# A change to a kernel

A Trainium2 kernel in Tile. Each change is traced through the code before it is run; then its result is given, and at the end why.

## The inputs

From the reference program:

~~~python
D_MODEL = 1024
BATCH = 1
SEQ = 1024
DEPTH = 1
GRID_W = 64
CTX_LEN = 256
N_BRANCH = 3
D_BR = D_MODEL // 2
HY_ORDER = 2
HY_BANDS = 16
HY_POS_DIM = 1 + 2 * HY_BANDS
HY_FILTER_HID = 64
HY_DECAY_SLOW = 3.07
HY_DECAY_FAST = 15.35
FN_GROUPS = 4
FN_GROUP_W = D_BR // FN_GROUPS
ML_HEADS = 4
ML_HD = D_BR // ML_HEADS
ML_CHUNK = 128
ML_FGATE_LO = 3.0
ML_FGATE_HI = 6.0
P_HY = 3 * D_BR
P_FN = D_BR
P_ML = 4 * D_BR
P_MLG = 4 * ML_HEADS
P_GATE = N_BRANCH * D_MODEL
OFF_FN = P_HY
OFF_ML = OFF_FN + P_FN
OFF_MLG = OFF_ML + P_ML
OFF_GATE = OFF_MLG + P_MLG
P_TOT = OFF_GATE + P_GATE
MOE_GROUPS = 4
MOE_PER_GROUP = 4
MOE_EXPERTS = MOE_GROUPS * MOE_PER_GROUP
MOE_TOPK = 2
EXPERT_HID = D_MODEL // 4
EPS = 1e-6
kernel_name = "hybrid_hyena_fnet_mlstm_hmoe_dit"
~~~

The reference program's inputs, by name, type and shape:

~~~text
x: float32 [1, 1024, 1024]
c: float32 [1, 1024]
ctx: float32 [1, 256, 1024]
c_ctx: float32 [1024]
ada_w: float32 [1, 1024, 6144]
ada_b: float32 [1, 6144]
norm1_w: float32 [1, 1024]
norm2_w: float32 [1, 1024]
w_in: float32 [1, 1024, 7184]
b_in: float32 [1, 7184]
hy_conv_w: float32 [1, 3, 3, 1536]
hy_conv_b: float32 [1, 1536]
hy_f_w1: float32 [1, 33, 64]
hy_f_b1: float32 [1, 64]
hy_f_w2: float32 [1, 64, 64]
hy_f_b2: float32 [1, 64]
hy_f_w3: float32 [1, 64, 2048]
hy_f_freq: float32 [1, 64]
hy_decay: float32 [1, 2, 2, 512]
hy_skip: float32 [1, 2, 512]
ml_conv_w: float32 [1, 3, 3, 1024]
ml_conv_b: float32 [1, 1024]
ml_norm_w: float32 [1, 512]
w_branch: float32 [1, 3, 512, 1024]
w_out: float32 [1, 1024, 1024]
moe_rg_w: float32 [1, 1024, 4]
moe_rg_b: float32 [1, 4]
moe_re_w: float32 [1, 1024, 16]
moe_re_b: float32 [1, 16]
moe_w_gate: float32 [1, 16, 1024, 256]
moe_w_up: float32 [1, 16, 1024, 256]
moe_w_down: float32 [1, 16, 256, 1024]
norm_f_w: float32 [1024]
~~~

## The kernel

This version passes the check below. Parts that the changes do not touch are left out, as marked.

~~~python
from contextlib import ExitStack
import numpy as np
import concourse.bass as bass
import concourse.tile as tile
from concourse import mybir
F32 = mybir.dt.float32
F32R = mybir.dt.float32r
I32 = mybir.dt.int32
AF = mybir.ActivationFunctionType
ALU = mybir.AluOpType
PSUM = bass.MemoryType.PSUM
DRAM = bass.MemoryType.DRAM
D = 1024
# ... lines 14 to 17 left out
LC = 256
EPS = 1e-6
NE = 16
LATE = 3
ORDER = [e for e in range(NE) if e not in (7, 11, 15)] + [7, 11, 15]
CAP = 224
HALF = CAP // 2
OVF = -(-(L - CAP) // 128)
ESTR = CAP + 128 * OVF
NOV = max(min(k * OVF, (2 * L - k * (CAP - 127)) // 128) for k in range(1, NE + 1))
def _constants():
# ... lines 29 to 39 left out
    nf = np.concatenate([n[:256], [256], 512 - n[1:256]])
# ... lines 41 to 55 left out
    def rows(m):
# ... lines 57 to 82 left out
    A = {}
# ... lines 84 to 134 left out
class Prog:
    def __init__(self, tc, A, out, dbg=None):
        self.tc, self.nc, self.A, self.out, self.dbg = tc, tc.nc, A, out, dbg or {}
# ... lines 138 to 141 left out
    def close(self, name):
        p, _ = self.pools.pop(name)
        p.__exit__(None, None, None)
    def t(self, pool, tag, bufs, dt=F32, shape=(128, 1024)):
        self.n += 1
        return self.pools[pool][1].tile(list(shape), dt, name=f"{tag}_{self.n}", tag=tag, bufs=bufs)
    def const(self, shape, dt=F32, name="c", pool="cp"):
        self.n += 1
        return self.pools[pool][1].tile(list(shape), dt, name=f"{name}_{self.n}", tag=f"{name}_{self.n}")
    def dram(self, shape, dt=F32, name="d"):
        self.n += 1
        return self.dp.tile(list(shape), dt, name=f"{name}_{self.n}", tag=f"{name}_{self.n}")
    PSB = {"gp": 2, "q": 4, "pb": 1, "acc": 6, "ph": 8}
    def ps(self, tag="pb", shape=(128, 1024)):
        self.n += 1
        pool = self.pg if tag == "gp" else self.pp
        return pool.tile(list(shape), F32, name=f"{tag}_{self.n}", tag=tag, bufs=self.PSB[tag])
# ... lines 159 to 170 left out
    def split(self, hi, lo, src, eng="v"):
        nc = self.nc
        self.copied = nc.scalar.copy(hi, src)
        return (nc.vector if eng == "v" else nc.gpsimd).tensor_sub(lo, src, hi.bitcast(F32))
    def load(self, pool, tag, bufs, src, shape=(128, 1024)):
# ... lines 176 to 178 left out
    def parts(self, pool, tag, bufs, src, eng="v"):
        hi, lo = (self.t(pool, tag + x, bufs, F32R, src.shape) for x in "hl")
# ... lines 181 to 184 left out
        mm(ps, lh, rh, start=start, stop=False)
        mm(ps, lh, rl, start=False, stop=False)
        mm(ps, ll, rh, start=False, stop=stop)
# ... lines 188 to 208 left out
    def load_const(self, key, eng=None, bc=None, name=None):
        a = self.A[key]
        shape = [128, a.shape[-1]] if bc else list(a.shape)
        t = self.const(shape, F32, name or key)
        (eng or self.nc.sync).dma_start(t, a.broadcast_to(shape) if bc else a)
        return t
    def stage_consts(self):
        nc = self.nc
        self.cvec = self.load_const("cvec")
        self.ada_b = self.load_const("ada_b")
        self.n1 = self.load_const("norm1")
        self.n2 = self.load_const("norm2")
# ... lines 221 to 228 stand in the diff
        nc.gpsimd.memset(self.eps, EPS)
    def stage_start(self):
        nc = self.nc
        self.pool("T")
        self.pool("TC", "right")
        self.pool("P")
        self.pool("F1", "right")
        self.cs = self.const([128, 8, 4], F32, "cs")
        nc.gpsimd.memset(self.cs, 0.0)
        cs = self.cs[:, :, 0:2]
        nc.scalar.activation(cs, self.cvec, AF.Silu)
        self.csr = self.const([128, 8, 4], F32R, "csr")
        self.split(self.csr[:, :, 0:2], self.csr[:, :, 2:4], cs)
        nc.scalar.activation(self.const([128, 1], F32, "se"), self.eps, AF.Sqrt)
        self.modc = self.const([128, 48], F32, "modc")
# ... lines 244 to 263 left out
    def ada_first(self):
# ... lines 265 to 269 left out
        self.sc, self.sh = self.const([128, 8, 2], F32, "sc"), self.const([128, 8, 2], F32, "sh")
        self.norm_in()
        self.hT = {"l": []}
        for g in range(4):
            p = self.ps("q", (128, 512))[:4]
            for i in range(4):
# ... lines 276 to 278 left out
                for j in range(2):
                    kk = 2 * i + j
# ... lines 281 to 284 left out
            row = self.t("F1", "ft", 8, F32, (4, 512))
# ... lines 286 to 296 left out
            for k in ks:
                t = self.xs[k]
                self.modulate(t, k, 0)
                hi, lo = self.t("T", "ht", 18, F32R), self.t("T", "ht", 18, F32R)
# ... lines 301 to 304 left out
    def ctx_in(self):
        nc = self.nc
        sh = (128, 4, LC)
# ... lines 308 to 312 left out
        p = self.ps("pb", (128, LC))
# ... lines 314 to 352 left out
    def norm_in(self):
# ... lines 354 to 371 left out
        p = self.ps("pb")
        for a in (0, 512):
            nc.tensor.matmul(p[:, a:a + 512], self.ones, dg[:, a:a + 512], start=True, stop=True)
        rb = self.t("F1", "ft", 8)
# ... lines 376 to 383 left out
        A = self.A
# ... lines 385 to 421 left out
            p = self.ps("pb")
# ... lines 423 to 432 left out
    def filt_fold(self):
        nc = self.nc
        A = self.A
# ... lines 436 to 438 left out
        pn = self.ps("pb", (128, 8))
        for o in range(2):
# ... lines 441 to 448 left out
            for i in range(4):
                hs = []
                for nt in (i, i + 4):
                    p = self.ps("pb", (128, 2, 512))
# ... lines 453 to 457 left out
                    nc.scalar.activation(e, dec.rearrange("p (d c) -> p d c", d=2), AF.Exp,
                                         scale=self.negt[:, nt:nt + 1])
# ... lines 460 to 463 left out
                    hf = h.rearrange("p d c -> p (d c)")
# ... lines 465 to 496 left out
    def filt_spectra(self):
        nc = self.nc
        A = self.A
        self.Kd = self.dram([4, 4, 128, 2, 512], name="Kd")
        self.Kl = self.dram([1, 2, 512], name="Kl")
        for kind in range(4):
            kd, row = {}, {}
# ... lines 504 to 518 left out
                p = self.ps("pb", (128, 2, 512))
# ... lines 520 to 527 left out
            for fb in (0, 2, 3, 1):
# ... lines 529 to 533 left out
                mh, ml = self.parts("F2", "fm", 2, self.load("F2", "fm", 1, src, (128, n, 128)), "g")
                k0 = 2 if kind < 2 and fb > 1 else 0
                p = self.ps("pb", (128, 2, 512))
# ... lines 537 to 540 left out
                kk = self.t("F2", "kk", 1, F32, (128, 2, 512))
# ... lines 542 to 601 left out
        A = self.A
# ... lines 603 to 622 left out
        for _ in range(NG):
# ... lines 624 to 626 left out
        for which, n in (("l", L), ("c", LC)):
# ... lines 628 to 740 left out
    def conv_in(self, src, half, tiles=None):
# ... lines 742 to 757 left out
        sh = (128, 2, 256)
# ... lines 759 to 774 left out
    def conv_fwd(self, ut, o, half, par, fb):
# ... lines 776 to 780 left out
        kk = self.t("C", "kk", 3, F32, (128, 2, 256))
        for im in range(2):
            nc.sync.dma_start(kk[:, im, :], self.Kd[2 * par + im, fb, :, o, cc])
            mh, ml = self.mat("f", par, im, fb)
# ... lines 785 to 801 left out
    def conv_inv(self, acc, y, o, half, par, fb):
# ... lines 803 to 806 left out
        for g in range(2):
            mh, ml = self.mat("i", par, g, fb)
# ... lines 809 to 874 left out
    def stage_conv(self):
# ... lines 876 to 882 left out
        ut, last, acc = {0: self.ut0}, [], {}
        for fb in (1, 2, 3):
            self.mat("f", 0, 0, fb)
        first = self.copied, self.lower
# ... lines 887 to 907 left out
        for _ in self.conv_out(acc[3], srcs[1], 1, 1, dsts[1]):
# ... lines 909 to 916 left out
    def stage_fnet(self):
        nc = self.nc
        A = self.A
        self.pool("N", "right")
        ch = self.t("N", "chm", 1, F32, (128, 256))
# ... lines 922 to 932 left out
        for g in range(4):
# ... lines 934 to 947 left out
            p = self.ps("pb", (128, 2, 2, 2, 128))
# ... lines 949 to 953 left out
            q = self.ps("pb", (128, 2, 512))
# ... lines 955 to 957 left out
            p = self.ps("pb", (128, 2, 512))
            for im in range(2):
                for i in range(2):
# ... lines 961 to 963 left out
                    for k in range(2):
                        mh, ml = mats[im, k]
# ... lines 966 to 976 left out
            o1 = self.t("N", "o1", 2, F32, (128, 512))
            nc.scalar.mul(o1, p[:, 1, :], s)
            y = self.t("N", "y", 2)
            for h in range(2):
                e, o = p[:, 0, 256 * h:256 * h + 256], o1[:, 256 * h:256 * h + 256]
                nc.vector.scalar_tensor_tensor(y[:, h:512:2], e, s, o, op0=ALU.mult, op1=ALU.add)
                lo = 1 - h
# ... lines 984 to 995 left out
        nc.vector.tensor_scalar(yi, x.bitcast(I32), 1, None, op0=ALU.logical_shift_right)
        nc.vector.tensor_scalar(yi, yi, -1.0, float(0x5F3759DF), op0=ALU.mult, op1=ALU.add)
        for _ in range(3):
# ... lines 999 to 1019 left out
        for which, n in (("c", LC), ("l", L)):
# ... lines 1021 to 1060 left out
                p = self.ps("pb", (128, nch, 36))
# ... lines 1062 to 1082 left out
    def stage_mlstm(self):
        nc = self.nc
        A = self.A
# ... lines 1086 to 1090 left out
        for d in range(2):
# ... lines 1092 to 1094 left out
            nc.gpsimd.affine_select(m, m, pattern=[[sgn, 128]], channel_multiplier=-sgn, base=0,
                                    compare_op=ALU.is_ge, fill=1e30)
# ... lines 1097 to 1100 left out
        for h in range(4):
            hs = slice(128 * h, 128 * h + 128)
# ... lines 1103 to 1113 left out
            p = self.ps("pb", (128, 8, 128))
# ... lines 1115 to 1117 left out
            p = self.ps("pb", (128, 2, 128))
# ... lines 1119 to 1124 left out
            for step in range(9):
                for d in range(2):
# ... lines 1127 to 1130 left out
                    p = self.ps("pb", (128, 130))
                    nc.tensor.matmul(p[:, :129], kn[:, c, :], vs[:, :129], start=True, stop=True)
                    if step == 0:
                        dst = self.t("M", f"s0{d}", 1, F32, (128, 130))
                        nc.vector.tensor_copy(dst[:, :129], p[:, :129])
                    else:
                        nxt = step - 1 if d == 0 else 8 - step
                        dst = st[d][:, nxt, :]
# ... lines 1139 to 1141 left out
            sT = self.ps("pb", (128, 8, 128))
# ... lines 1143 to 1158 left out
                    p = self.ps("pb", (128, 2, 512))
# ... lines 1160 to 1182 left out
            rs = self.rsqrt("M", "nwt", ss, 8)
# ... lines 1184 to 1186 left out
            p = self.ps("pb", (128, 8, 128))
# ... lines 1188 to 1198 left out
    def stage_merge(self):
        nc = self.nc
        A = self.A
# ... lines 1202 to 1208 left out
        for n, br in enumerate((2, 1, 0)):
            yh, yl = [], []
            for ct in range(4):
                h, l = self.parts("G", "y", 5, self.load("GA", "y", 2, self.yd[br, ct]))
                yh.append(h), yl.append(l)
            for d in range(8):
                mh, ml = self.parts("GA", "m", 3, self.load("GA", "m", 2, A["w_br"][br, d], (128, 4, 128)), "g")
                g = self.t("GT", "g", 3)
                nc.sync.dma_start(g, self.gd[br, d])
                p = self.ps("pb")
                acc = self.acc[d // 4][:, d % 4, :]
                for a in (0, 512):
                    for k in range(4):
                        self.mm3(p[:, a:a + 512], mh[:, k, :], ml[:, k, :], yh[k][:, a:a + 512], yl[k][:, a:a + 512],
# ... lines 1223 to 1228 left out
                if n == 1:
                    self.wo.append(self.parts("WO", "w", 8, self.load("GT", "w", 2, A["w_out"][d])))
        self.close("GT")
        self.close("G")
        self.close("GA")
    def stage_out(self):
        nc = self.nc
        A = self.A
        self.h2d = self.dram([L, D], name="h2d")
# ... lines 1238 to 1251 stand in the diff
        nc.sync.dma_start(rw, A["r_w"])
        self.wsel = cs([128, 16], "wsel")
# ... lines 1254 to 1281 stand in the diff
        prep, rstd, sel = {}, {}, {}
        def job(e):
            i = ORDER.index(e)
            k = i - NE + LATE
            extra = {} if k < 0 else dict(out=lambda h: self.oidx[:HALF, 2 * k + h:2 * k + h + 1],
                                                late=lambda h: self.yl[k * CAP + HALF * h:k * CAP + HALF * h + HALF, :])
            return dict(extra, pool="E", w=("X", "x", 8) if i % 2 else ("EW", "w", 6), n=HALF, halves=2, last=e == ORDER[-1],
                        idx=lambda h: self.idx[:, NE * h + e:NE * h + e + 1],
                        wgu=lambda i: A["w_gu"][e, i].rearrange("p k h -> p (k h)"),
                        wdn=lambda k: A["w_dn"][e, :, k, :],
                        dst=lambda h: self.sidx[:HALF, NE * h + e:NE * h + e + 1])
        jobs = [job(e) for e in ORDER]
        self.jobs = jobs
        self.exp_fetch(jobs[0])
        def split_m(t):
            s = slice(128 * t, 128 * t + 128)
            prep[t] = []
            for k in (0, 4):
                mh, ml = self.t("OM", "mh", 4, F32R, (128, 4, 128)), self.t("OM", "ml", 4, F32R, (128, 4, 128))
                nc.scalar.mul(mh, acc[k // 4][:, :, s], 0.5)
                nc.vector.scalar_tensor_tensor(ml, acc[k // 4][:, :, s], 0.5, mh.bitcast(F32), op0=ALU.mult,
                                               op1=ALU.subtract)
                prep[t].append((mh, ml))
        def product(t, q):
            a = 512 * q
            p = self.ps("ph", (128, 512))
            for k in range(8):
                mh, ml = prep[t][k // 4]
# ... lines 1310 to 1312 left out
            if q == 0:
                hs[t] = self.t("O", "h", 2)
                ss[t] = self.t("O", "ss", 2, F32, (128, 2))
                hT[t] = []
            h = hs[t][:, a:a + 512]
# ... lines 1318 to 1321 left out
        def transpose(t, q):
            x = self.x1[t][:, 512 * q:512 * q + 512]
            p = self.ps("ph", (128, 4, 128))
            for k in range(4):
                nc.tensor.transpose(p[:, k, :], x[:, 128 * k:128 * k + 128], self.ident)
            hT[t].append(self.t("O", "hT", 2, F32, (128, 4, 128)))
            nc.scalar.copy(hT[t][q], p)
            h = hs[t][:, 512 * q:512 * q + 512]
            nc.scalar.activation(h, x, AF.Square, accum_out=ss[t][:, q:q + 1])
            nc.gpsimd.tensor_mul(h, x, sc2[:, 512 * q:512 * q + 512])
            if q == 0:
                nc.vector.tensor_scalar(ss[t][:, 0:1], ss[t][:, 0:1], 1.0 / D, EPS, op0=ALU.mult, op1=ALU.add)
        def logits(t):
            p = self.ps("ph", (128, 20))
            for k in range(8):
                nc.tensor.matmul(p, hT[t][k // 4][:, k % 4, :], rw[:, k, :], start=k == 0, stop=k == 7)
# ... lines 1338 to 1344 stand in the diff
            nc.gpsimd.tensor_add(h, h, sh2)
            nc.sync.dma_start(self.h2d[128 * t:128 * t + 128, :], h)
        hs, ss, hT = {}, {}, {}
        split_m(0), split_m(1)
        for t in range(9):
            if t < 8:
                product(t, 0)
            if t == 0:
                q = self.ps("ph", (128, 20))
                for k in range(8):
                    nc.tensor.matmul(q, self.ones, rs[:, k, :], start=k == 0, stop=k == 7)
                nc.vector.tensor_add(rb, rb, q)
# ... lines 1357 to 1363 left out
                if t + 2 < 8:
                    split_m(t + 2)
            if t:
                self.rank(t - 1, sel[t - 1], tri, tok)
        self.psum("moe")
        self.close("O")
# ... lines 1370 to 1432 stand in the diff
        j["rows"] = []
        for h in range(j["halves"]):
            x = self.t(pool, "xg", 4, F32, (n, D))
            nc.gpsimd.indirect_dma_start(out=x, out_offset=None, in_=self.h2d,
                                         in_offset=bass.IndirectOffsetOnAxis(ap=j["idx"](h), axis=0))
            j["rows"].append(x)
    def take(self, out, src, ix, **kw):
        self.nc.gpsimd.indirect_dma_start(out=out, out_offset=None, in_=src,
                                          in_offset=bass.IndirectOffsetOnAxis(ap=ix, axis=0), **kw)
    def put(self, out, ix, src, **kw):
        return self.nc.gpsimd.indirect_dma_start(out=out, out_offset=bass.IndirectOffsetOnAxis(ap=ix, axis=0), in_=src,
                                          in_offset=None, **kw)
    def exp_gate(self, j, e):
        w = [self.t("E", "wt", 4, F32, (HALF, NE)) for _ in range(2)]
        for h in range(2):
            self.take(w[h], self.wd, j["idx"](h))
        j["weight"] = lambda h: w[h][:, e:e + 1]
    def exp_fetch(self, j):
        j["m"] = [self.load(*j["w"], j["wgu"](i) if i < 4 else j["wdn"](i - 4)) for i in range(6)]
    def exp_weights(self, j):
        pool = j["pool"]
        j["gu"], j["dn"], j["pins"] = [], [], []
        for i, m in enumerate(j["m"]):
            tag, bufs = ("g", 5) if i < 4 or i == 5 and j["last"] else ("d", 3)
            mh, ml = (self.t(pool, tag + x, bufs, F32R, m.shape) for x in "hl")
            lo = self.split(mh, ml, m, "g" if i % 2 else "v")
            j["pins"].append((self.copied, lo))
            j["gu" if i < 4 else "dn"].append((mh, ml))
    def exp_rows(self, j):
        nc = self.nc
        pool, n, halves = j["pool"], j["n"], j["halves"]
        w = halves * n
        xh, xl = self.t(pool, "xh", 2, F32R, (128, 8, w)), self.t(pool, "xl", 2, F32R, (128, 8, w))
        for q in range(2):
            p = self.ps("pb", (128, 2, 512))
            for k in range(4):
                for h in range(halves):
                    o = (k % 2) * w + h * n
                    kk = 4 * q + k
                    nc.tensor.transpose(p[:, k // 2, o:o + n], j["rows"][h][:, 128 * kk:128 * kk + 128],
                                        self.ident[:n, :n])
            src = p[:, :, :2 * w]
            hv = xh[:, 4 * q:4 * q + 4, :].rearrange("p (a b) n -> p a (b n)", a=2)
            lv = xl[:, 4 * q:4 * q + 4, :].rearrange("p (a b) n -> p a (b n)", a=2)
            self.split(hv, lv, src)
        j["x"] = xh, xl
    def exp_up(self, j, between=None):
        nc = self.nc
        pool, w = j["pool"], j["n"] * j["halves"]
        xh, xl = j["x"]
        p = self.ps("pb", (128, 2, 512))
        for hb in range(4):
            if hb == 2 and between:
                between()
            o = p[:, hb // 2, (hb % 2) * w:(hb % 2) * w + w]
            gh, gl = j["gu"][hb]
            for k in range(8):
                c = slice(128 * k, 128 * k + 128)
                self.mm3(o, gh[:, c], gl[:, c], xh[:, k, :], xl[:, k, :], k == 0, k == 7)
# ... lines 1492 to 1494 left out
        ah, al = self.t(pool, "ah", 2, F32R, (128, 2 * w)), self.t(pool, "al", 2, F32R, (128, 2 * w))
        j["al"] = self.split(ah, al, a)
        j["a"] = ah, al
    def exp_down(self, j):
        nc = self.nc
        pool, n, w = j["pool"], j["n"], j["n"] * j["halves"]
        ah, al = j["a"]
        j["y"] = []
        for h in range(j["halves"]):
            p = self.ps("pb", (128, 2, 512))
            for k in range(2):
                for b in range(2):
                    s = slice(k * w + h * n, k * w + h * n + n)
                    c = slice(512 * b, 512 * b + 512)
                    self.mm3(p[:n, b, :], ah[:, s], al[:, s], j["dn"][k][0][:, c], j["dn"][k][1][:, c], k == 0, k == 1)
            y = self.t(*j["tags"][h])[:n] if "tags" in j else self.t(pool, "y", 2, F32, (n, D))
            nc.vector.scalar_tensor_tensor(y, p[:n].rearrange("p a b -> p (a b)"), j["weight"](h), self.mod5[:n],
                                           op0=ALU.mult, op1=ALU.mult)
            j["y"].append(y)
            if "late" in j:
                if "tags" not in j:
                    nc.sync.dma_start(j["late"](h), y)
                nc.vector.tensor_add(j["sum"][h], j["sum"][h], y)
            else:
                self.put(self.sum, j["dst"](h), y, compute_op=ALU.add)
    def stage_experts(self):
        nc = self.nc
# ... lines 1522 to 1527 stand in the diff
        self.scattered, self.rest_out, self.in_loop = [], [], False
        with self.tc.issue_after(self.last.ins):
            self.exp_weights(jobs[0])
        with self.tc.high_priority():
            self.exp_load(jobs[0])
            self.exp_load(jobs[1])
        self.exp_fetch(jobs[1])
        self.exp_rows(jobs[0])
        for e in range(NE):
            if e + 2 < NE:
                self.exp_load(jobs[e + 2])
                self.exp_fetch(jobs[e + 2])
            between = {0: lambda: self.exp_rows(jobs[1]), NE - 3: lambda: self.exp_down(jobs[NE - 4]),
                       NE - 2: lambda: self.exp_down(jobs[NE - 3])}.get(e)
            self.exp_up(jobs[e], between)
            if e + 1 < NE:
                self.exp_weights(jobs[e + 1])
            if e == 0:
                with self.tc.issue_after(self.last.ins):
                    self.stage_weights()
            self.exp_gate(jobs[e], ORDER[e])
            if e == NE - 2:
                with self.tc.issue_after(jobs[-1]["pins"][3][1].ins):
                    self.late_load(jobs[-2], "X", "x", 8)
                    self.late_load(jobs[-1], "X", "x", 8)
                self.rest_norm(jobs[-1]["pins"][2][0], jobs[-2]["silu"], jobs[-2]["al"])
            if e == NE - 1:
                with self.tc.issue_after(jobs[e]["silu"].ins), self.tc.issue_after(jobs[e]["al"].ins):
                    self.late(jobs[-3], "gg")
                jobs[-2]["tags"] = (("X", "x", 8),) * 2
            if e and not between:
                self.exp_down(jobs[e - 1])
            if e + 2 < NE:
                self.exp_rows(jobs[e + 2])
            if e == 2:
                with self.tc.issue_after(self.last.ins):
                    self.stage_slots()
            if 4 <= e < 12:
                t = e - 4
                ix = self.t("E", "ix", 2, I32, (128, 2))
                with self.tc.issue_after(jobs[e]["al"].ins):
                    nc.vector.tensor_copy(ix, self.slot[:, 2 * t:2 * t + 2])
                if t == 0:
                    nc.vector.tensor_scalar(self.tok, self.tok, -float(L), None, op0=ALU.add)
                for k in range(2):
                    nc.gpsimd.indirect_dma_start(out=self.table[2 * (t % 2) + k],
                                                 out_offset=bass.IndirectOffsetOnAxis(ap=ix[:, k:k + 1], axis=0),
                                                 in_=self.tok[:, t:t + 1], in_offset=None)
            if e == NE - LATE:
                self.rest_load()
                self.late_load(jobs[-3], "E", "xg", 4)
                self.scratch = self.t("E", "sq", 1)
        self.late(jobs[-2])
        jobs[-1]["tags"] = ("EW", "w", 6), ("EW", "w", 6)
        self.exp_down(jobs[-1])
        self.late(jobs[-1])
        self.close("E")
    def rest_load(self):
        self.xr = []
        for t in range(8):
            x = self.t(*(("X", "x", 8) if t < 2 else ("EW", "w", 6) if t < 7 else ("E", "xg", 4)))
            self.nc.sync.dma_start(x, self.sum[128 * t:128 * t + 128, :])
            self.xr.append(x)
    def rest_norm(self, act, act2, dve):
        nc = self.nc
        ss = self.t("V", "ss", 1, F32, (128, 8))
        for a, i in ((0, act), (4, act2)):
            with self.tc.issue_after(i.ins):
                for t in range(a, a + 4):
                    nc.scalar.activation(self.scratch, self.xr[t], AF.Square, accum_out=ss[:, t:t + 1])
        with self.tc.issue_after(dve.ins):
# ... lines 1599 to 1608 left out
    def late(self, j, eng="vv"):
        for h in range(2):
            last = self.late_norm("E", HALF, j["sum"][h], self.scratch[:HALF], eng[h])
# ... lines 1612 to 1614 left out
    def late_load(self, j, *tag):
        j["sum"] = []
        for h in range(2):
            x = self.t(*tag, F32, (128 if tag[0] == "X" else HALF, D))[:HALF]
            self.take(x, self.sum, j["idx"](h))
            j["sum"].append(x)
    def late_norm(self, pool, n, x, o, eng="v"):
# ... lines 1622 to 1624 left out
        nc.scalar.activation(r, r, AF.Sqrt, bias=self.eps[:n], scale=1.0 / D)
        nc.vector.reciprocal(r, r)
        if eng == "v":
            return nc.vector.scalar_tensor_tensor(x, x, r, self.nf[:n], op0=ALU.mult, op1=ALU.mult)
        nc.scalar.activation(x, x, AF.Copy, scale=r)
        return nc.gpsimd.tensor_mul(x, x, self.nf[:n])
    def late_out(self, x, idx):
        i = self.put(self.out, idx, x)
        replaced = self.scattered if self.in_loop else self.rest_out
        for before in () if self.in_loop else self.scattered:
            self.tc.declare_no_dep(i.ins, before.ins, reason="other rows")
        for before in replaced:
            self.tc.add_manual_dep(i.ins, before.ins.name,
                                   mybir.DependencyInfo(mybir.DependencyClass.Sync, mybir.DependencyReason.DATA),
                                   reason="the rows that these replace")
        if not self.in_loop:
            self.scattered.append(i)
    def stage_weights(self):
        nc = self.nc
        v = nc.vector
# ... lines 1645 to 1654 stand in the diff
        v.reciprocal(w2[:, :, 0], se)
        v.tensor_mul(w2[:, :, 1], w2[:, :, 0], z)
        j, d = s("oht", (128, 16, 16)), s("dense", (128, 8, 16))
        v.tensor_mul(j, self.ohs, self.wsel.unsqueeze(2).to_broadcast([128, 16, 16]))
        j = j.rearrange("p (t k) e -> p t k e", k=2)
        v.tensor_add(d, j[:, :, 0, :], j[:, :, 1, :])
# ... lines 1661 to 1667 stand in the diff
        nc.gpsimd.iota(ii, pattern=[[0, 1]], base=0, channel_multiplier=1)
        v.tensor_copy(ic, ii)
        self.ic = ic
        no = s("no", (128, 2 * NE))
        for h in range(2):
            x, r = s(f"rank{h}", (128, 1)), s(f"behind{h}", (128, 1))
            v.tensor_scalar(x, ic, float(HALF * h), None, op0=ALU.add)
            v.tensor_scalar(r, ic, float(HALF * h + L), None, op0=ALU.add)
            v.tensor_scalar(no[:, NE * h:NE * h + NE], n, x, r, op0=ALU.is_le, op1=ALU.mult)
        self.sidx = self.const([128, 2 * NE], I32, "sidx", "RC")
        v.tensor_add(self.sidx[:HALF], self.idx, no[:HALF])
        self.oidx = self.const([128, 2 * LATE], I32, "oidx", "RC")
        for k in range(2 * LATE):
            c = NE * (k % 2) + ORDER[k // 2 - LATE]
            x = no[:HALF, c:c + 1]
            v.tensor_scalar(x, x, 0.0, float(256 * (k // 2)), op0=ALU.is_gt, op1=ALU.mult)
            v.tensor_add(self.oidx[:HALF, k:k + 1], self.sidx[:HALF, c:c + 1], x)
    def stage_slots(self):
        nc = self.nc
        v = nc.vector
        X = mybir.AxisListType.X
        sh = (128, 16, OVF)
        s = lambda tag, shape, dt=F32: self.t("V", tag, 1, dt, shape)
        n, ic = self.count, self.ic
        jc, ec, rc = s("jc", sh), s("ec", sh), s("rc", sh)
        for j in range(OVF):
            nc.gpsimd.memset(jc[:, :, j:j + 1], float(j))
        for e in range(NE):
            nc.gpsimd.memset(ec[:, e, :], float(e))
        v.tensor_scalar(rc, jc, 128.0, float(CAP), op0=ALU.mult, op1=ALU.add)
        bc = lambda x: x.unsqueeze(2).to_broadcast(list(sh))
        valid, cnt, one, cum = s("valid", sh), s("cnt", (128, 16)), s("one", (128, 16)), s("cum", (128, 17))
        v.tensor_tensor(valid, bc(n), rc, op=ALU.is_gt)
        v.tensor_reduce(cnt, valid, axis=X, op=ALU.add)
# ... lines 1702 to 1704 left out
        pl = s("pl", sh)
        v.tensor_add(pl, jc, bc(cum[:, :16]))
        v.scalar_tensor_tensor(pl, pl, ic, valid, op0=ALU.is_equal, op1=ALU.mult)
        res = s("res", (128, 2))
        v.scalar_tensor_tensor(rc, ec, float(ESTR), rc, op0=ALU.mult, op1=ALU.add)
        for i, m in ((0, rc), (1, ec)):
            t = s(f"t{i}", sh)
            v.tensor_mul(t, m, pl)
            v.tensor_reduce(res[:, i:i + 1], t.rearrange("p e j -> p (e j)"), axis=X, op=ALU.add)
        row = s("row", (1, 96))
        resd = self.resd = self.dram([1, 2, 32], name="resd")
        nc.sync.dma_start(resd.rearrange("o i p -> (o p) i"), res[:32, :])
        nc.sync.dma_start(row[:, :64], resd.rearrange("o i p -> o (i p)"))
        v.tensor_copy(row[:, 64:65], cum[0:1, 16:17])
        ri = s("ri", (1, 96), I32)
        v.tensor_copy(ri[:, :65], row[:, :65])
        self.ovf = ri
        t, c, self.slot = s("oht", (128, 16, 16)), s("ohc", (128, 16)), s("slot", (128, 16))
        v.tensor_mul(t, self.ohs, ec[:, :, 0].unsqueeze(1).to_broadcast([128, 16, 16]))
        v.tensor_reduce(c, t, axis=X, op=ALU.add)
        v.scalar_tensor_tensor(self.slot, c, float(ESTR), self.place, op0=ALU.mult, op1=ALU.add)
        lc, near, row = s("lc", (128, 16)), s("cnt", (128, 16)), s("lrow", (128, 8))
        nc.gpsimd.memset(lc, 0.0)
        v.tensor_scalar(near, self.place, float(CAP), None, op0=ALU.is_lt)
        for k, e in enumerate(ORDER[-LATE:]):
            m = s("one", (128, 16))
            v.tensor_scalar(m, self.place, -1.0, float((LATE - k) * CAP), op0=ALU.mult, op1=ALU.add)
            v.scalar_tensor_tensor(m, c, float(e), m, op0=ALU.is_equal, op1=ALU.mult)
            v.tensor_add(lc, lc, m)
        v.tensor_mul(lc, lc, near)
        v.tensor_reduce(row, lc.rearrange("p (t k) -> p t k", k=2), axis=X, op=ALU.add)
        v.tensor_scalar(row, row, -1.0, float(LATE * CAP), op0=ALU.mult, op1=ALU.add)
        self.ld = self.dram([L, 1], name="ld")
        nc.sync.dma_start(self.ld.rearrange("(t p) o -> p (t o)", p=128), row)
    def stage_overflow(self):
        nc = self.nc
        A = self.A
        ri = self.ovf
        count = nc.values_load(ri[0:1, 64:65], min_val=0, max_val=NOV)
# ... lines 1744 to 1746 left out
        with self.tc.For_i(0, count, 1) as i:
            r = nc.values_load(ri[0:1, bass.ds(i, 1)], engines=[SP], min_val=0, max_val=NE * ESTR - 128)
            e = nc.values_load(ri[0:1, bass.ds(i + 32, 1)], engines=[SP], min_val=0, max_val=NE - 1)
            tf, ti, to = self.t("W", "tf", 1, F32, (128, 4)), *(self.t("W", f"ti{k}", 1, I32, (128, 1)) for k in range(2))
# ... lines 1751 to 1766 left out
            j = dict(pool="W", w=("W", "w", 3), n=128, halves=1, last=False, idx=lambda h: ti, weight=lambda h: w,
                     wgu=lambda k: A["w_gu"][bass.ds(e, 1), k].rearrange("o p k h -> p (o k h)"),
                     wdn=lambda k: A["w_dn"][bass.ds(e, 1), :, k, :].rearrange("o p d -> p (o d)"),
                     dst=lambda h: to)
# ... lines 1771 to 1787 left out
    A = pack(inputs)
# ... lines 1789 to 1798 left out
~~~

## The check

Each version is built for the chip and then run in the instruction-level simulator with its race detector on. The run must end, and the outputs must be finite and agree with the reference within bounds. A version can fail by a data race, a semaphore race, a deadlock, NaN or inf, wrong values, a read of memory that it has not written, or a refusal by the build. The simulator fills memory that was never written with NaN and refuses most reads of bytes that still belong to an earlier tile. Tile gives a tile its slot at its first write; tiles of one tag take their slots in the order in which the code first writes them, while other ready work may be reordered; a deadlock over slots is found when the kernel is built.

## Change 1, to the kernel above

~~~diff
--- before.py
+++ after.py
@@ -221,8 +221,9 @@
         self.ident = self.load_const("ident", nc.scalar)
         self.b_cols = self.load_const("b_cols", nc.scalar)
         self.b_mlg = self.load_const("b_mlg", nc.scalar)
-        self.ones = self.const([128, 128], F32, "ones")
-        nc.gpsimd.memset(self.ones, 1.0)
+        self.onesr = self.const([128, 128], F32R, "ones")
+        nc.gpsimd.memset(self.onesr, 1.0)
+        self.ones = self.onesr.bitcast(F32)
         self.bh = self.const([128, 48], F32, "bh")
         nc.vector.tensor_scalar(self.bh, self.b_cols, 0.5, None, op0=ALU.mult)
         self.eps = self.const([128, 1], F32, "eps")
@@ -1238,14 +1239,7 @@
         self.psum("out")
         self.pool("RC", "right")
         cs = lambda shape, name, dt=F32: self.const(shape, dt, name, "RC")
-        io4, self.ios = cs([128, 4], "io4"), cs([128, HALF], "ios")
-        tok, tri = cs([128, 8], "tok"), cs([128, 128], "tri")
-        self.tok = tok
-        for j in range(4):
-            nc.gpsimd.memset(io4[:, j:j + 1], float(j - 100))
-        nc.gpsimd.memset(tri, 1.0)
-        nc.gpsimd.affine_select(tri, tri, pattern=[[1, 128]], channel_multiplier=-1, base=0, compare_op=ALU.is_gt,
-                                fill=0.0)
+        self.tok = tok = cs([128, 8], "tok")
         rb = cs([128, 20], "r_b")
         nc.sync.dma_start(rb, A["r_b"].broadcast_to([128, 20]))
         rw = cs([128, 8, 20], "r_w")
@@ -1254,28 +1248,39 @@
         self.place, self.ohs = cs([128, 16], "place"), cs([128, 16, 16], "ohs")
         self.idxf, self.idx = cs([HALF, 2 * NE], "idxf"), cs([HALF, 2 * NE], "idx", I32)
         nc.gpsimd.memset(self.idxf, 0.0)
-        self.logit, self.gmax, self.emax = cs([128, 8, 20], "logit"), cs([128, 8], "gmax"), cs([128, 8, 2], "emax")
-        asum = cs([128, 16], "asum")
+        self.logit = cs([128, 8, 20], "logit")
+        asum = cs([128, 16], "asum", F32R)
         nc.gpsimd.memset(asum, 0.0)
         self.asum = asum
         self.pool("X", "right")
         self.pool("EW", "right")
         self.pool("OM")
         self.pool("O")
-        for dst, n, step, ch in ((self.ios, HALF, 1, 0), (tok, 8, 128, 1)):
+        c = lambda shape, name, dt=F32: self.const(shape, dt, name, "O")
+        self.ios, tri = c([128, CAP], "ios"), c([128, 128], "tri", F32R)
+        for dst, n, step, ch in ((self.ios, CAP, 1, 0), (tok, 8, 128, 1)):
             i = self.t("O", "h", 2, I32, (128, n))
             nc.gpsimd.iota(i, pattern=[[step, n]], base=0, channel_multiplier=ch)
             nc.gpsimd.tensor_copy(dst, i)
+        i = self.t("O", "h", 2, F32, (128, 128))
+        nc.gpsimd.memset(i, 1.0)
+        nc.gpsimd.affine_select(i, i, pattern=[[1, 128]], channel_multiplier=-1, base=0, compare_op=ALU.is_gt, fill=0.0)
+        nc.gpsimd.tensor_copy(tri, i)
+        self.before, self.first = c([128, 4, 4], "before"), c([128, 2, 4], "first")
+        nc.gpsimd.memset(self.before, 0.0)
+        for j in range(4):
+            if j:
+                nc.gpsimd.memset(self.before[:, j, :j], 1.0)
+            for k in range(2):
+                nc.gpsimd.memset(self.first[:, k, j:j + 1], float(k - 3 + j))
         gate, sh2, sc2 = (self.row_bc("O", f"row{i}", i) for i in (0, 1, 2))
-        self.nf = self.t("X", "nf", 1)
-        nc.sync.dma_start(self.nf, A["normf"].broadcast_to([128, D]))
         self.x1 = []
         for t in range(8):
             x = self.t("X", "x", 8)
             nc.sync.dma_start(x, A["x"][128 * t:128 * t + 128, :])
             self.x1.append(x)
         cols = lambda i: self.mcol[:, 8 * i:8 * i + 8].unsqueeze(2).to_broadcast([128, 8, 20])
-        rs = self.t("O", "rws", 1, F32, (128, 8, 20))
+        rs = self.t("O", "h", 2, F32, (128, 8, 20))
         nc.vector.tensor_mul(rs, rw, cols(1))
         nc.vector.tensor_mul(rw, rw, cols(2))
         acc, wo = self.acc, self.wo
@@ -1338,7 +1343,7 @@
             r = rstd[t] = self.t("O", "rstd", 2, F32, (128, 1))
             nc.scalar.activation(r, ss[t][:, 1:2], AF.Sqrt, bias=ss[t][:, 0:1], scale=1.0 / D)
             nc.vector.reciprocal(r, r)
-            sel[t] = self.route(t, p, r, rb, io4)
+            sel[t] = self.route(t, p, r, rb)
         def norm(t):
             h = hs[t]
             nc.scalar.activation(h, h, AF.Copy, scale=rstd[t])
@@ -1370,63 +1375,46 @@
         self.close("OM")
         self.close("WO")
         self.close("MT")
-    def route(self, t, p, rstd, rb, io4):
-        nc = self.nc
-        v = nc.vector
-        def s(tag, n, dt=F32):
-            return self.t("O", "r" + tag, 2, dt, (128, n))
+    def route(self, t, p, rstd, rb):
+        v = self.nc.vector
+        s = lambda tag, *n: self.t("O", "r" + tag, 1, F32, (128,) + n)
         lg = self.logit[:, t, :]
         v.scalar_tensor_tensor(lg, p[:, :20], rstd, rb, op0=ALU.mult, op1=ALU.add)
-        X = mybir.AxisListType.X
-        def first_max(x, m):
-            c, f, o = s("c", 4), s("f", 1), self.t("O", "roh", 6, F32, (128, 4))
-            v.tensor_reduce(m, x, axis=X, op=ALU.max)
-            v.scalar_tensor_tensor(c, x, m, io4, op0=ALU.is_equal, op1=ALU.mult)
-            v.tensor_reduce(f, c, axis=X, op=ALU.min)
-            v.tensor_scalar(o, io4, f, None, op0=ALU.is_equal)
-            return o
-        goh = first_max(lg[:, :4], self.gmax[:, t:t + 1])
-        le = lg[:, 4:].rearrange("p (g e) -> p g e", g=4)
-        pr = s("pr", 16)
-        v.tensor_mul(pr.rearrange("p (g e) -> p g e", g=4), le, goh.unsqueeze(2).to_broadcast([128, 4, 4]))
-        ein = s("ein", 4)
-        v.tensor_reduce(ein, pr.rearrange("p (g e) -> p e g", g=4), axis=X, op=ALU.add)
-        o1 = first_max(ein, self.emax[:, t, 0:1])
-        ein2 = s("ein2", 4)
-        v.scalar_tensor_tensor(ein2, o1, -1e30, ein, op0=ALU.mult, op1=ALU.add)
-        o2 = first_max(ein2, self.emax[:, t, 1:2])
-        a = []
-        for o in (o1, o2):
-            b = self.ohs[:, 2 * t + len(a), :]
-            v.tensor_mul(b.rearrange("p (g e) -> p g e", g=4), goh.unsqueeze(2).to_broadcast([128, 4, 4]),
-                         o.unsqueeze(1).to_broadcast([128, 4, 4]))
-            a.append(b)
-        al = s("al", 16)
-        v.tensor_add(al, a[0], a[1])
+        x = lg.rearrange("p (g e) -> p g e", e=4)
+        sh = [128, 5, 4, 4]
+        ge, c, r, o = s("ge", 5, 4, 4), s("c", 5, 4, 4), s("r", 5, 4), s("o", 2, 5, 4)
+        v.tensor_tensor(ge, x.unsqueeze(2).to_broadcast(sh), x.unsqueeze(3).to_broadcast(sh), op=ALU.is_ge)
+        v.tensor_mul(ge, ge, self.before.unsqueeze(1).to_broadcast(sh))
+        v.tensor_sub(c, ge, ge.rearrange("p g i j -> p g j i"))
+        v.tensor_reduce(r, c, axis=mybir.AxisListType.X, op=ALU.add)
+        v.tensor_tensor(o, r.unsqueeze(1).to_broadcast([128, 2, 5, 4]),
+                        self.first.unsqueeze(2).to_broadcast([128, 2, 5, 4]), op=ALU.is_equal)
+        g = o[:, 0, 0, :].unsqueeze(1).unsqueeze(3).to_broadcast([128, 2, 4, 4])
+        oh = self.ohs[:, 2 * t:2 * t + 2, :]
+        v.tensor_mul(oh.rearrange("p k (g e) -> p k g e", g=4), o[:, :, 1:, :], g)
+        al = self.t("O", "ral", 2, F32R, (128, 16))
+        v.tensor_add(al, oh[:, 0, :], oh[:, 1, :])
         return al
     def rank(self, t, al, tri, tok):
         nc = self.nc
         v = nc.vector
-        s = lambda tag, *n: self.t("O", "r" + tag, 2, F32, (128,) + n)
         p = self.ps("ph", (128, 512))
         q, ix = p[:, :16], p[:HALF, 16:16 + 2 * NE]
         nc.tensor.matmul(q, tri, al, start=True, stop=False)
-        nc.tensor.matmul(q, self.ones, self.asum, start=False, stop=True)
+        nc.tensor.matmul(q, self.onesr, self.asum, start=False, stop=True)
         oh, r = self.ohs[:, 2 * t:2 * t + 2, :], self.place[:, 2 * t:2 * t + 2]
-        j, hf, sl, w, b, a = s("j", 2, 16), s("hf", 2), s("sl", 2), s("w", 2, 2), s("b", 2, 2, 16), self.t("O", "ra", 1, F32, (128, 2, HALF))
+        j, b = self.t("O", "rj", 2, F32, (128, 2, 16)), self.t("O", "rb", 2, F32R, (128, 2, 16))
+        v.tensor_scalar(b, oh, tok[:, t:t + 1], None, op0=ALU.mult)
         v.tensor_mul(j, oh, q.unsqueeze(1).to_broadcast([128, 2, 16]))
         v.tensor_reduce(r, j, axis=mybir.AxisListType.X, op=ALU.add)
-        v.tensor_scalar(hf, r, float(HALF), None, op0=ALU.is_ge)
-        v.scalar_tensor_tensor(sl, hf, -float(HALF), r, op0=ALU.mult, op1=ALU.add)
-        v.tensor_tensor(a, self.ios.unsqueeze(1).to_broadcast([128, 2, HALF]),
-                        sl.unsqueeze(2).to_broadcast([128, 2, HALF]), op=ALU.is_equal)
-        v.tensor_scalar(w[:, :, 1], hf, tok[:, t:t + 1], None, op0=ALU.mult)
-        v.tensor_scalar(w[:, :, 0], r, float(HALF), tok[:, t:t + 1], op0=ALU.is_lt, op1=ALU.mult)
-        v.tensor_mul(b, oh.unsqueeze(2).to_broadcast([128, 2, 2, 16]), w.unsqueeze(3).to_broadcast([128, 2, 2, 16]))
         for k in range(2):
-            nc.tensor.matmul(ix, a[:, k, :], b[:, k].rearrange("p h e -> p (h e)"), start=k == 0, stop=k == 1)
+            a = self.t("O", "ra", 2, F32R, (128, CAP))
+            v.tensor_scalar(a, self.ios, r[:, k:k + 1], None, op0=ALU.is_equal)
+            for h in range(2):
+                nc.tensor.matmul(ix[:, NE * h:NE * h + NE], a[:, HALF * h:HALF * h + HALF], b[:, k, :],
+                                 start=k == 0 and h == 0, stop=k == 1)
         self.last = v.tensor_add(self.idx if t == 7 else self.idxf, self.idxf, ix)
-        v.tensor_add(self.asum, self.asum, al)
+        v.tensor_add(self.asum, self.asum.bitcast(F32), al.bitcast(F32))
     def exp_load(self, j):
         nc = self.nc
         pool, n = j["pool"], j["n"]
@@ -1522,6 +1510,8 @@
         A = self.A
         self.pool("E5")
         self.mod5 = self.row_bc("E5", "mod5", 3)
+        self.nf = self.t("E5", "nf", 1)
+        nc.sync.dma_start(self.nf, A["normf"].broadcast_to([128, D]))
         self.pool("V")
         self.pool("E")
         jobs = self.jobs
@@ -1645,10 +1635,16 @@
         X = mybir.AxisListType.X
         s = lambda tag, shape, dt=F32: self.t("V", tag, 1, dt, shape)
         ex, se, z = s("ex", (128, 8, 4)), s("se", (128, 8)), s("z", (128, 8))
-        v.tensor_sub(ex, self.logit[:, :, :4], self.gmax.unsqueeze(2).to_broadcast([128, 8, 4]))
+        j, gmax, emax = s("oht", (128, 16, 16)), s("gmax", (128, 8)), s("emax", (128, 8, 2))
+        v.tensor_reduce(gmax, self.logit[:, :, :4], axis=X, op=ALU.max)
+        j = j.rearrange("p (t k) e -> p t k e", k=2)
+        v.tensor_mul(j, self.ohs.rearrange("p (t k) e -> p t k e", k=2),
+                     self.logit[:, :, 4:].unsqueeze(2).to_broadcast([128, 8, 2, 16]))
+        v.tensor_reduce(emax, j, axis=X, op=ALU.add)
+        v.tensor_sub(ex, self.logit[:, :, :4], gmax.unsqueeze(2).to_broadcast([128, 8, 4]))
         nc.scalar.activation(ex, ex, AF.Exp)
         v.tensor_reduce(se, ex, axis=X, op=ALU.add)
-        v.tensor_sub(z, self.emax[:, :, 1], self.emax[:, :, 0])
+        v.tensor_sub(z, emax[:, :, 1], emax[:, :, 0])
         nc.scalar.activation(z, z, AF.Exp)
         v.scalar_tensor_tensor(se, z, 1.0, se, op0=ALU.add, op1=ALU.mult)
         w2 = self.wsel.rearrange("p (t k) -> p t k", k=2)
@@ -1661,7 +1657,7 @@
         self.wd = self.dram([L, NE], name="wd")
         nc.sync.dma_start(self.wd.rearrange("(t p) c -> p t c", p=128), d)
         p = self.ps("pb", (128, 16))
-        nc.tensor.matmul(p, self.ones, self.asum, start=True, stop=True)
+        nc.tensor.matmul(p, self.onesr, self.asum, start=True, stop=True)
         n = self.count = s("n", (128, 16))
         v.tensor_copy(n, p)
         ii, ic = s("ii", (128, 1), I32), s("ic", (128, 1))
~~~

### Trace

1. Hunks in order.
- Constants: `self.onesr` is F32R, memset on GpSimd, and `self.ones` is its F32 bitcast.
- RC pool: `io4`, `ios`, `tri`, `gmax` and `emax` leave; `asum` becomes F32R.
- Pool O: gains `ios` [128,224], `tri` F32R, `before`, `first`. Tag `h` (bufs 2) now also serves an F32 scratch and `rs`. `nf` leaves X.
- `route`: pairwise comparisons over [128,5,4,4].
- `rank`: four F32R matmuls into `ix`, sharing one PSUM tile with `q`.
- `stage_experts`: `nf` goes into E5.
- `stage_weights`: `gmax` and `emax` are rebuilt from `logit` and `ohs`; the count matmul uses `onesr`.

2. Is `self.ones` still sound? `nc.gpsimd.memset(self.onesr, 1.0)` writes the same 512 bytes per partition that the F32 view reads. 1.0 is exact in either type. Bitcasting a tile is a form already in use, as in `mh.bitcast(F32)`. A memset with F32R output has no printed precedent, though GpSimd already writes F32R through `split`. The Trainium skill does not list the dtypes of a memset, so a small doubt remains.

3. Tag `h` in pool O, two slots of 4096 bytes. First writes run: iota for `ios` (A), iota for `tok` (B), triangle scratch (A), `rs` (B), `hs[0]` (A), `hs[1]` (B). Could `hs[1]` wait for an `rs` that is still needed? The only printed read of `rs` is `nc.tensor.matmul(q, self.ones, rs[:, k, :], ...)` at t == 0, coded after `product(0, 0)` and before `product(1, 0)`. `product(0, 0)` takes A, whose scratch ends at `nc.gpsimd.tensor_copy(tri, i)`. `hs[1]` is created at t = 1, after the reads of `rs`. No cycle arises. From `hs[2]` on, the two slots alternate between `h` tiles alone, as before.

4. `tri`: the scratch holds 1.0, and `affine_select` keeps f − p > 0. As lhsT this gives out[f] = sum over p < f, the exclusive count. The copy to F32R rounds nothing in 0 and 1. `tok[p,t]` = 128t + p, and every row of `ios` is 0..223.

5. `route` by index. `x` is [128,5,4]: row 0 the group logits, rows 1 to 4 the expert logits. `x.unsqueeze(2)` varies with the last axis j and `x.unsqueeze(3)` with i, so `ge[i,j]` = x_j >= x_i. `self.before[:, j, :j]` is 1 where the second index is below the first, so j < i survives.
`c[i,j] = ge[i,j] - ge[j,i]` sums to r_i = #(j<i, x_j>=x_i) − #(j>i, x_i>=x_j). The descending rank with ties to the lower index is r_i + 3 − i. Rank k therefore means r_i = k − 3 + i, and `float(k - 3 + j)` is that number.
Test: x = (5,7,7,1). r_0 = 0−1 = −1, rank 2; r_1 = 0−2 = −2, rank 0; r_2 = 1−1 = 0, rank 1; r_3 = 3, rank 3. The old `first_max` also took the lowest index on a tie.

6. Shapes. `o` is [128,2,5,4]; `o[:, 0, 0, :]` broadcasts the group one-hot over k and e. Then `oh[k,g,e] = o[k,1+g,e] * group[g]`. Every operand has three free dimensions, the number that the removed `b` with [128,2,2,16] used. All start at partition 0, so no pair of inputs crosses quadrants. `al` is F32R with 0 or 1. Tags `rge`, `rc`, `rr`, `ro` have one slot each, and every read is inside the same call. Only `al` leaves; it has two slots and is read by `rank(t - 1, ...)`. The exact trip of `logits` is in left-out lines, but two slots is the old count as well.

7. `rank`, PSUM bits. `p` is one bank: `q` columns 0..15, `ix` columns 16..47. `q` opens with start on `tri` and closes with `onesr`. `r` reads it through `j`; `a` needs `r`; so the first `ix` matmul follows the read of `q`.
Does h = 1, k = 0 with start False accumulate onto stale data? The start at k = 0, h = 0 writes 112 partitions, touching all four quadrants, and by the Trainium skill's PSUM page clears the bits of the whole bank there. Columns 32..47 then have clear bits, so that matmul overwrites. k = 1 adds in both halves. No second start intervenes, and `q` is not accumulated into again.

8. Values in `rank`. `a` is 1 at slot r for r < 224 and nowhere for r >= 224, matching the old split into halves. `a[:, 112h:112h+112]` pairs with `ix[:, 16h:16h+16]`, the layout `NE * h + e` that `idx` reads. `b` carries token numbers up to 1023, ten bits, through F32R; each slot receives one nonzero term. The Trainium skill gives no mantissa width for F32R. The kernel's three-product `mm3` drops only the low-times-low term, which would be poor at eight bits, so ten bits probably survive.
t = 0 reads `asum` zeros; t = 3 reads the sum of three `al`; after t = 7 it holds all eight, at most 16 per partition. The final write reads `self.asum.bitcast(F32)` and writes F32R, exact for such integers.

9. Matmul operands: `tri`/`al`, `onesr`/`asum` and `a`/`b` are F32R pairs, each written as F32R by a compute instruction. M is 128 or 112 and N is 16. M = 112 in F32R already occurs in `exp_down`. `ra` takes two tiles per rank with two slots, released by their two matmuls, so the next rank can proceed.

10. `stage_weights`. `j` is [128,8,2,16]; one-hot times logit, summed over e, gives the chosen logit exactly, since the other terms are zero. `emax` [128,8,2] matches the reduced shape. Column 1 minus column 0 is second minus first, as before. The second `oht` tile is first written after the first is reduced. `gmax` is written before `ex` reads it.

11. `nf`: E5 opens before V and E and is not closed in printed lines; it also holds `mod5`, which later stages use. The DMA precedes all `late_norm` reads. X loses 4 KiB and E5 gains it. In pool O, `ios`, `tri` and the `ra` slots add about 2.4 KiB, against X's 4 KiB and the smaller RC. Printed reads of `ios` and `tri` all come before `self.close("O")`; left-out lines of `stage_overflow` cannot be checked.

12. Weighing: the riskiest access is the h = 1, k = 0 matmul without start, closed by `start=k == 0 and h == 0` clearing the whole bank first. Sharing tag `h` with `rs` closes by code order. Residual doubts are the F32R memset and F32R width. The forecast is a pass.

Verdict before the run: it passes the check (chance of passing: 80 in 100).

### Result

The version was refused by the build.

~~~text
AssertionError: memset: ap has dtype dt.float32r, which MEMSET cannot write (the compiler back end fails NEFF generation with NCC_IXCG864, an ISA check); memset a float32 bitcast of the access pattern instead, ap.bitcast(dt.float32), which fills it with the constant's float32 bits (a float32r matmul truncates the low 12 mantissa bits of whatever the tile holds)
  line 1792, in kernel: Prog(tc, aps, out).run()
  line 205, in run: f()
  line 225, in stage_consts: nc.gpsimd.memset(self.onesr, 1.0)
~~~

## Trying a fix

The build refuses a MEMSET whose output is `dt.float32r`. The traceback names line 225, `nc.gpsimd.memset(self.onesr, 1.0)`: the change made this tile F32R, where the earlier version filled an F32 `ones`. Step 2 raised the dtype as a doubt but left it open. `stage_consts` stopped the build before it reached the same slip in `stage_out`, where `asum` became F32R and `nc.gpsimd.memset(asum, 0.0)` remained. A repair can write the same bytes through F32 views and keep both tiles F32R for the matmuls in `rank` and `stage_weights`. Bitcasting at the two fills does that without an F32 scratch tile and a copy. The printed memsets of `i`, `before` and `first` already have F32 outputs, and `tri` is filled by a copy.

~~~diff
--- before.py
+++ after.py
@@ -223,5 +223,5 @@
         self.b_mlg = self.load_const("b_mlg", nc.scalar)
         self.onesr = self.const([128, 128], F32R, "ones")
-        nc.gpsimd.memset(self.onesr, 1.0)
+        nc.gpsimd.memset(self.onesr.bitcast(F32), 1.0)
         self.ones = self.onesr.bitcast(F32)
         self.bh = self.const([128, 48], F32, "bh")
@@ -1251,5 +1251,5 @@
         self.logit = cs([128, 8, 20], "logit")
         asum = cs([128, 16], "asum", F32R)
-        nc.gpsimd.memset(asum, 0.0)
+        nc.gpsimd.memset(asum.bitcast(F32), 0.0)
         self.asum = asum
         self.pool("X", "right")
~~~

Both fills now have F32 outputs, as the message asks. The bits of 1.0 and 0.0 end in zeros, so losing 12 low mantissa bits changes neither; token numbers up to 1023 also fit in what remains. No tile, slot or byte is added. The remaining risk is a fault that the early stop hid: a rule on F32R matmul operands written through F32 views, pool space, or the shared start in `rank`. A pass is likely. Chance of passing: 82 in 100.

The patched version stopped with an error in the simulator.

~~~text
RuntimeError: I-10420: start=False matmul into ph_1933_10405 outside an open accumulation group in that PSUM bank (none started, already stopped, or the data belongs to another group): missing start=True?
~~~

### A second try, on top of the first

The run shows that the first fault is gone: the build passed both fills, and a second fault that it hid now shows. I-10420 is a `start=False` matmul into a tile of tag `ph`, likely the one in `rank`. There the change interleaves two groups in one bank: k = 0 opens only h = 0, h = 1 adds with no start in its own columns 32 to 47, and at k = 1 the h = 0 matmul stops before the h = 1 matmul adds. The message does not tell which of these h = 1 matmuls it is: its alternatives include none started and already stopped. Step 7 argued from cleared bits and overlooked the open group. A repair can give each half its own start and stop; one group then has to be finished before the next opens, because a second start inside an open group would clear its bits.

~~~diff
--- before.py
+++ after.py
@@ -1408,10 +1408,11 @@
         v.tensor_mul(j, oh, q.unsqueeze(1).to_broadcast([128, 2, 16]))
         v.tensor_reduce(r, j, axis=mybir.AxisListType.X, op=ALU.add)
+        a = [self.t("O", "ra", 2, F32R, (128, CAP)) for _ in range(2)]
         for k in range(2):
-            a = self.t("O", "ra", 2, F32R, (128, CAP))
-            v.tensor_scalar(a, self.ios, r[:, k:k + 1], None, op0=ALU.is_equal)
-            for h in range(2):
-                nc.tensor.matmul(ix[:, NE * h:NE * h + NE], a[:, HALF * h:HALF * h + HALF], b[:, k, :],
-                                 start=k == 0 and h == 0, stop=k == 1)
+            v.tensor_scalar(a[k], self.ios, r[:, k:k + 1], None, op0=ALU.is_equal)
+        for h in range(2):
+            for k in range(2):
+                nc.tensor.matmul(ix[:, NE * h:NE * h + NE], a[k][:, HALF * h:HALF * h + HALF], b[:, k, :],
+                                 start=k == 0, stop=k == 1)
         self.last = v.tensor_add(self.idx if t == 7 else self.idxf, self.idxf, ix)
         v.tensor_add(self.asum, self.asum.bitcast(F32), al.bitcast(F32))
~~~

Each half is now one group of two matmuls, closed before the next opens. The h = 1 start clears bits but not the finished h = 0 data, and `exp_up` already packs two such groups per bank in F32R before reading them. Both `ra` tiles live together in their two slots, and both are written before the matmuls, so no slot cycle arises. What remains is any fault later in the run, such as wrong values from F32R or in `stage_weights`. Chance of passing: 87 in 100.

The patched version passed the check.

The run confirms two F32 fills with two ordered groups in `rank`, and the values agree; no run took the `asum` fill or either half of the regrouping alone, and nothing was run on a chip. The two fills cure the build's refusal, and both tries keep the change. The regrouping only quiets the simulator's check: by the rules of the Trainium skill's PSUM page, the interleaved order would already have given the same sums.

## Why change 1 failed

The rule for the refusal is the tool message's own: MEMSET cannot write a float32r access pattern. Before the change both fills went to F32 tiles, which kept these lines clear of it.

The second rule is the simulator's: a matmul without start must fall inside an open accumulation group in that PSUM bank, as the message puts it. Before the change `ix` was one group over all its columns, opened at k = 0 and stopped at k = 1. The objection is to the grouping, since cleared bits make a matmul without start overwrite. The same page shows why a start on both k = 0 matmuls in the interleaved order would be wrong: the second would clear the bits of the first half, whose k = 1 matmul would then overwrite.

On a chip. The build refuses this version, so no program exists and nothing reaches a chip.

The trace in hindsight. Step 2 went wrong. It noted "A memset with F32R output has no printed precedent", then let the write through because "GpSimd already writes F32R through `split`". That precedent is a `tensor_sub`, which says nothing about MEMSET. The printed parts of the earlier kernel memset only F32 tiles (`self.cs`, `self.eps`, `self.idxf`, `asum`). The diff itself builds `tri` as an F32 scratch, memset and selected, then copied into F32R, a detour that hints at the limit.

No step opened `nc.gpsimd.memset(asum, 0.0)` as a legality question; step 8 only says "t = 0 reads `asum` zeros". Step 9's "each written as F32R by a compute instruction" treated both memsets as legal writers.

Step 7 asked the right question about stale data and its bit argument holds, but it never asked whether a group was open for columns 32 to 47, nor what the stop of h = 0 at k = 1 did to the h = 1 matmul after it. The build's refusal hid this until the first try ran. Step 12 did rank this matmul as the riskiest access and then dismissed it by the same bit argument; it left the memset among residual doubts.

Step 8's "ten bits probably survive" is settled by the message: 12 of 23 mantissa bits go and 11 stay, enough for 1023. Step 11's "about 2.4 KiB" is a little off: `ios` (896 bytes), `tri` (512) and one more 896-byte `ra` slot add 2304 bytes, 2.25 KiB before padding. The forecast of a pass was false.

To carry over. When a change turns a tile into F32R, check each instruction that writes it by its own opcode: a memset of an F32R access pattern is refused by the build and can be given a float32 output instead, through a bitcast or through a float32 scratch tile and a copy, even where `tensor_sub` or a copy may write F32R. When it splits one PSUM group into column ranges of one bank on the same quadrants, give each range its own start and stop and finish one before opening the next; cleared bits alone do not satisfy the check.
